# A change to a kernel

A Trainium2 kernel in Tile. Each change is traced through the code before it is run; then its result is given, and at the end why.

## The reference

~~~python
import jax, jax.numpy as jnp
from jax import lax
import numpy as np
D_MODEL = 1024
BATCH = 1
SEQ = 2048
DEPTH = 1
GLA_HEADS = 4
GLA_WIDTH = 512
GLA_DV = GLA_WIDTH // GLA_HEADS
GLA_DK = GLA_DV // 2
GLA_KEY = GLA_HEADS * GLA_DK
GATE_RANK = 16
GATE_NORMALIZER = 16.0
GLA_CHUNK = 64
SG_GROUPS = 4
SG_WIDTH = 512
SG_CH = SG_WIDTH // SG_GROUPS
SG_CHUNK = 128
MIX_WIDTH = GLA_WIDTH + SG_WIDTH
D_FF = -(-8 * D_MODEL // (3 * 256)) * 256
NORM_EPS = 1e-5
W_Q = GLA_KEY
W_K = GLA_KEY
W_V = GLA_WIDTH
W_GLR = GATE_RANK
W_GOUT = GLA_WIDTH
W_SU = SG_WIDTH
W_SV = SG_WIDTH
IN_COLS = W_Q + W_K + W_V + W_GLR + W_GOUT + W_SU + W_SV
SPLITS = (W_Q,
          W_Q + W_K,
          W_Q + W_K + W_V,
          W_Q + W_K + W_V + W_GLR,
          W_Q + W_K + W_V + W_GLR + W_GOUT,
          W_Q + W_K + W_V + W_GLR + W_GOUT + W_SU)
kernel_name = "gla_sgu_parallel_hybrid_block"
def rms_norm(x, w):
    xf = x.astype(jnp.float32)
    y = xf * lax.rsqrt(jnp.mean(xf * xf, axis=-1, keepdims=True) + NORM_EPS)
    return (y * w.astype(jnp.float32)).astype(x.dtype)
def layer_norm(x, w, b):
    xf = x.astype(jnp.float32)
    mu = jnp.mean(xf, axis=-1, keepdims=True)
    var = jnp.mean(jnp.square(xf - mu), axis=-1, keepdims=True)
    y = (xf - mu) * lax.rsqrt(var + NORM_EPS)
    return (y * w.astype(jnp.float32) + b.astype(jnp.float32)).astype(x.dtype)
def gla_chunked(q, k, v, log_a):
    B, T, H, DK = q.shape
    DV = v.shape[-1]
    C = GLA_CHUNK
    N = T // C
    def blk(t):
        return t.reshape(B, N, C, H, t.shape[-1])
    q, k, v, log_a = blk(q), blk(k), blk(v), blk(log_a)
    b = jnp.cumsum(log_a, axis=2)
    b_last = b[:, :, -1:]
    q_dec = q * jnp.exp(b)
    k_inv = k * jnp.exp(-b)
    k_end = k * jnp.exp(b_last - b)
    scores = jnp.einsum('bnihd,bnjhd->bnhij', q_dec, k_inv)
    causal = jnp.tril(jnp.ones((C, C), dtype=bool))
    scores = jnp.where(causal, scores, jnp.zeros((), scores.dtype))
    o_intra = jnp.einsum('bnhij,bnjhe->bnihe', scores, v)
    u = jnp.einsum('bnjhd,bnjhe->nbhde', k_end, v)
    decay = jnp.moveaxis(jnp.exp(b_last[:, :, 0]), 1, 0)
    def step(state, inp):
        d, un = inp
        return d[..., None] * state + un, state
    s0 = jnp.zeros((B, H, DK, DV), q.dtype)
    _, s_prev = lax.scan(step, s0, (decay, u))
    o_inter = jnp.einsum('bnihd,nbhde->bnihe', q_dec, s_prev)
    return (o_intra + o_inter).reshape(B, T, H, DV)
def spatial_gate(u, v, ln_w, ln_b, w_s, b_s):
    B, T, G, Cc = v.shape
    N = T // SG_CHUNK
    v = layer_norm(v, ln_w, ln_b).reshape(B, N, SG_CHUNK, G, Cc)
    causal = jnp.tril(jnp.ones((SG_CHUNK, SG_CHUNK), dtype=bool))
    w = jnp.where(causal, w_s, jnp.zeros((), w_s.dtype))
    mixed = jnp.einsum('gts,bnsgc->bntgc', w, v) + jnp.transpose(b_s)[None, None, :, :, None]
    return u * mixed.reshape(B, T, G, Cc)
def setup_inputs(seed: int = 0) -> dict:
    key = jax.random.key(seed)
    ks = jax.random.split(key, 20)
    f32 = jnp.float32
    def nrm(k, shape, scale):
        return jax.random.normal(k, shape, f32) * scale
    return {
        "x": jax.random.normal(ks[0], (BATCH, SEQ, D_MODEL), f32),
        "norm1_w": 1.0 + nrm(ks[1], (DEPTH, D_MODEL), 0.02),
        "w_in": nrm(ks[2], (DEPTH, D_MODEL, IN_COLS), D_MODEL ** -0.5),
        "w_gate_up": nrm(ks[3], (DEPTH, GATE_RANK, GLA_KEY), GATE_RANK ** -0.5),
        "b_gate_up": nrm(ks[4], (DEPTH, GLA_KEY), 0.1),
        "gla_norm_w": 1.0 + nrm(ks[5], (DEPTH, GLA_DV), 0.02),
        "sg_ln_w": 1.0 + nrm(ks[6], (DEPTH, SG_GROUPS, SG_CH), 0.02),
        "sg_ln_b": nrm(ks[7], (DEPTH, SG_GROUPS, SG_CH), 0.02),
        "sg_w_s": nrm(ks[8], (DEPTH, SG_GROUPS, SG_CHUNK, SG_CHUNK), SG_CHUNK ** -0.5),
        "sg_b_s": 1.0 + nrm(ks[9], (DEPTH, SG_GROUPS, SG_CHUNK), 0.02),
        "w_out": nrm(ks[10], (DEPTH, MIX_WIDTH, D_MODEL), MIX_WIDTH ** -0.5),
        "norm2_w": 1.0 + nrm(ks[11], (DEPTH, D_MODEL), 0.02),
        "w_ffn_gate": nrm(ks[12], (DEPTH, D_MODEL, D_FF), D_MODEL ** -0.5),
        "w_ffn_up": nrm(ks[13], (DEPTH, D_MODEL, D_FF), D_MODEL ** -0.5),
        "w_ffn_down": nrm(ks[14], (DEPTH, D_FF, D_MODEL), D_FF ** -0.5),
        "final_norm_w": 1.0 + nrm(ks[15], (D_MODEL,), 0.02),
    }
def reference(x, norm1_w, w_in, w_gate_up, b_gate_up, gla_norm_w, sg_ln_w, sg_ln_b,
              sg_w_s, sg_b_s, w_out, norm2_w, w_ffn_gate, w_ffn_up, w_ffn_down,
              final_norm_w):
    B, T, _ = x.shape
    f32 = jnp.float32
    h = x
    for l in range(DEPTH):
        n = rms_norm(h, norm1_w[l])
        z = jnp.einsum('btd,dc->btc', n, w_in[l])
        q, k, v, g_lr, g_out, su, sv = jnp.split(z, SPLITS, axis=-1)
        qh = q.reshape(B, T, GLA_HEADS, GLA_DK).astype(f32) * (GLA_DK ** -0.5)
        kh = k.reshape(B, T, GLA_HEADS, GLA_DK).astype(f32)
        vh = v.reshape(B, T, GLA_HEADS, GLA_DV).astype(f32)
        gk = jnp.einsum('btr,rk->btk', g_lr, w_gate_up[l]) + b_gate_up[l]
        log_a = (jax.nn.log_sigmoid(gk.astype(f32)) / GATE_NORMALIZER).reshape(B, T, GLA_HEADS, GLA_DK)
        o = gla_chunked(qh, kh, vh, log_a)
        o = rms_norm(o, gla_norm_w[l]) * jax.nn.silu(g_out.reshape(B, T, GLA_HEADS, GLA_DV).astype(f32))
        o_gla = o.reshape(B, T, GLA_WIDTH).astype(x.dtype)
        su = jax.nn.gelu(su, approximate=False).reshape(B, T, SG_GROUPS, SG_CH)
        sv = jax.nn.gelu(sv, approximate=False).reshape(B, T, SG_GROUPS, SG_CH)
        o_sg = spatial_gate(su, sv, sg_ln_w[l], sg_ln_b[l], sg_w_s[l], sg_b_s[l]).reshape(B, T, SG_WIDTH)
        mix = jnp.concatenate([o_gla, o_sg], axis=-1)
        h = h + jnp.einsum('btc,cd->btd', mix, w_out[l])
        n2 = rms_norm(h, norm2_w[l])
        a = jnp.einsum('btd,df->btf', n2, w_ffn_gate[l])
        bu = jnp.einsum('btd,df->btf', n2, w_ffn_up[l])
        h = h + jnp.einsum('btf,fd->btd', jax.nn.silu(a) * bu, w_ffn_down[l])
    return rms_norm(h, final_norm_w)
_first_inputs = setup_inputs
def setup_inputs(seed=0):
    import zlib
    import numpy as np
    out = dict(_first_inputs(seed))
    spreads = {}
    factors = {'b_gate_up': 3.391,
     'gla_norm_w': 6.367,
     'sg_ln_w': 8.0,
     'sg_ln_b': 8.0,
     'sg_b_s': 7.039,
     'norm2_w': 4.461,
     'final_norm_w': 2.863}
    for name, (base, spread) in spreads.items():
        noise = np.random.default_rng([zlib.crc32(name.encode()), seed]).standard_normal(out[name].shape)
        drawn = base * np.exp(spread * noise) if base else spread * noise
        out[name] = __import__('jax').numpy.asarray(drawn.astype(out[name].dtype))
    for name, factor in factors.items():
        out[name] = (out[name] * factor).astype(out[name].dtype)
    return out
_narrow_inputs = setup_inputs
def setup_inputs(seed=0):
    out = dict(_narrow_inputs(seed))
    wider = {'gla_norm_w': 3.64, 'sg_ln_w': 4.49, 'sg_ln_b': 4.52, 'sg_b_s': 3.78, 'final_norm_w': 3.22}
    for name, times in wider.items():
        mean = out[name].mean()
        out[name] = (mean + times * (out[name] - mean)).astype(out[name].dtype)
    return out
_drawn_inputs = setup_inputs
def setup_inputs(seed=0):
    import zlib
    import numpy as np
    out = dict(_drawn_inputs(seed))
    spreads = {}
    factors = {}
    for name, (base, spread) in spreads.items():
        noise = np.random.default_rng([zlib.crc32(name.encode()), seed]).standard_normal(out[name].shape)
        drawn = base * np.exp(spread * noise) if base else spread * noise
        out[name] = __import__('jax').numpy.asarray(drawn.astype(out[name].dtype))
    for name, factor in factors.items():
        out[name] = (out[name] * factor).astype(out[name].dtype)
    return out
~~~

## The kernel

This version passes the check below. Lines that stand in the diff are not repeated here, as marked.

~~~python
from contextlib import ExitStack
import concourse.bass as bass
import concourse.tile as tile
from concourse import mybir
from concourse.masks import make_identity
from concourse._compat import with_exitstack
F32 = mybir.dt.float32
F32R = mybir.dt.float32r
I32 = mybir.dt.int32
BF16 = mybir.dt.bfloat16
AF = mybir.ActivationFunctionType
ALU = mybir.AluOpType
P = 128
D = 1024
T = 2048
NB = 512
TT = NB // P
KD = D // P
HEADS = 4
DK = 64
DV = 128
RANK = 16
# ... lines 23 to 29 stand in the diff
def hybrid_block(ctx, tc, x, norm1_w, w_in, w_gate_up, b_gate_up, gla_norm_w, sg_ln_w, sg_ln_b,
                 sg_w_s, sg_b_s, w_out, norm2_w, w_ffn_gate, w_ffn_up, w_ffn_down, final_norm_w, out):
    nc = tc.nc
# ... lines 33 to 43 stand in the diff
    def ps():
# ... lines 45 to 110 stand in the diff
    def load_w(srcs, a, b):
        raw = view(rawp, F32, "raw", a, b)
        o = 0
        for s in srcs:
            nc.sync.dma_start(raw[:, :, o:o + s.shape[2]], s)
            o += s.shape[2]
# ... lines 117 to 124 stand in the diff
        nc.tensor.matmul(o, lhsT=lh, rhs=rl, start=False, stop=False)
        nc.tensor.matmul(o, lhsT=lh, rhs=rh, start=False, stop=last)
    def rsq(dst, ss, n, k):
        nc.vector.tensor_scalar(dst, ss, 1.0 / n, EPS, ALU.mult, ALU.add)
        nc.gpsimd.tensor_tensor(dst, dst, half[:, :k], ALU.pow)
    def row_rstd(src):
        junk = tp.tile([P, D], BF16, name="junk", tag="tp")
        st = sm.tile([P, 2], F32, name="st")
        nc.scalar.activation(junk, src, AF.Square, accum_out=st[:, 0:1])
        rsq(st[:, 1:2], st[:, 0:1], D, 1)
# ... lines 135 to 353 stand in the diff
def kernel(**inputs):
    import numpy as _np
    import concourse.bacc as _bacc
    import concourse.tile as _tile
    from concourse import mybir as _mybir
    from concourse.bass_utils import run_bass_kernel_spmd as _run
    nc = _bacc.Bacc("TRN2", target_bir_lowering=False, num_devices=1)
    arrays, args = {}, []
    for name in _INS:
        a = _np.ascontiguousarray(inputs[name])
        arrays[f"in_{name}_dram"] = a
        args.append(nc.dram_tensor(f"in_{name}_dram", a.shape, _mybir.dt.from_np(a.dtype), kind="ExternalInput").ap())
    for i, (shape, dtype) in enumerate(_OUTS):
        dt = _mybir.dt.from_np(_np.dtype(dtype))
        args.append(nc.dram_tensor(f"out_{i}_dram", shape, dt, kind="ExternalOutput").ap())
    with _tile.TileContext(nc) as tc:
        hybrid_block(tc, *args)
    r = _run(nc, [arrays], core_ids=[0])
    got = tuple(r.results[0][f"out_{i}_dram"] for i in range(len(_OUTS)))
    return got[0]
~~~

## The check

Each version is built for the chip and then run in the instruction-level simulator with its race detector on. The run must end, and the outputs must be finite and agree with the reference within bounds. A version can fail by a data race, a semaphore race, a deadlock, NaN or inf, wrong values, a read of memory that it has not written, or a refusal by the build. The simulator fills memory that was never written with NaN and refuses most reads of bytes that still belong to an earlier tile. Tile gives a tile its slot at its first write; tiles of one tag take their slots in the order in which the code first writes them, while other ready work may be reordered; a deadlock over slots is found when the kernel is built.

## Change 1, to the kernel above

~~~diff
--- before.py
+++ after.py
@@ -23,7 +23,7 @@
 CH = 64
 DFF = 2816
 NF = DFF // P
-FH = NF // 2
+FCH = (8, 8, 6)
 EPS = 1e-5
 C_V, C_GLR, C_GOUT, C_SU, C_SV = 512, 1024, 1040, 1552, 2064
 @with_exitstack
@@ -33,11 +33,10 @@
     x2, o2 = x[0], out[0]
     w_in, w_out, w_g, w_u, w_d = w_in[0], w_out[0], w_ffn_gate[0], w_ffn_up[0], w_ffn_down[0]
     const = ctx.enter_context(tc.tile_pool(name="const", bufs=1))
-    big = ctx.enter_context(tc.tile_pool(name="big", bufs=11))
-    xp = ctx.enter_context(tc.tile_pool(name="xp", bufs=4))
-    gp = ctx.enter_context(tc.tile_pool(name="gp", bufs=1))
-    rawp = ctx.enter_context(tc.tile_pool(name="rawp", bufs=3))
+    big = ctx.enter_context(tc.tile_pool(name="big", bufs=14))
+    rawp = ctx.enter_context(tc.tile_pool(name="rawp", bufs=2))
     wp = ctx.enter_context(tc.tile_pool(name="wp", bufs=4))
+    xsp = ctx.enter_context(tc.tile_pool(name="xsp", bufs=2))
     tp = ctx.enter_context(tc.tile_pool(name="tp", bufs=5))
     sm = ctx.enter_context(tc.tile_pool(name="sm", bufs=4))
     psp = ctx.enter_context(tc.tile_pool(name="psp", bufs=8, space=bass.MemoryType.PSUM))
@@ -45,66 +44,33 @@
         return psp.tile([P, 512], F32, name="ps", tag="ps")
     def bigt(dt, name):
         return big.tile([P, 4, 512], dt, name=name, tag="big")
+    def tpt(name, dt=F32):
+        return tp.tile([P, 512], dt, name=name, tag="tp")
     def f32(ap):
         return ap.bitcast(F32)
+    bg = []
+    def tick():
+        for g in list(bg):
+            if next(g, bg) is bg:
+                bg.remove(g)
+    def finish(g):
+        while g in bg:
+            if next(g, bg) is bg:
+                bg.remove(g)
+    def start(g):
+        bg.append(g)
+        return g
+    half = const.tile([P, 4], F32, name="half")
+    nc.vector.memset(half, -0.5)
     ident = const.tile([P, P], F32, name="ident")
     make_identity(nc, ident)
-    NV = 8 + 8 + 2 + 4
-    vecs = const.tile([NV, P], F32, name="vecs")
-    nc.sync.dma_start(vecs[0:8], norm1_w.rearrange("o (t p) -> (o t) p", p=P))
-    nc.sync.dma_start(vecs[8:16], norm2_w.rearrange("o (t p) -> (o t) p", p=P))
-    nc.sync.dma_start(vecs[16:18], b_gate_up.rearrange("o (t p) -> (o t) p", p=P))
-    nc.sync.dma_start(vecs[18:22], sg_ln_w[0])
-    pv = ps()
-    nc.tensor.transpose(pv[:, :NV], vecs, ident[:NV, :NV])
-    cols = const.tile([P, NV], F32, name="cols")
-    nc.vector.tensor_copy(cols, pv[:, :NV])
-    n1c, n2c, bgc, lnwc = cols[:, 0:8], cols[:, 8:16], cols[:, 16:18], cols[:, 18:22]
-    fw = const.tile([P, D], F32, name="fw")
-    nc.sync.dma_start(fw, final_norm_w.partition_broadcast(P))
-    gnw = const.tile([P, DV], F32, name="gnw")
-    nc.sync.dma_start(gnw, gla_norm_w[0].partition_broadcast(P))
-    wup = const.tile([RANK, 2 * P], F32, name="wup")
-    nc.sync.dma_start(wup, w_gate_up[0])
-    half = const.tile([P, 4], F32, name="half")
-    nc.vector.memset(half, -0.5)
-    zeros = const.tile([P, P], F32, name="zeros")
-    nc.vector.memset(zeros, 0.0)
-    carry = const.tile([P, NB // CH, CH], F32, name="carry")
-    nc.vector.memset(carry, 1.0)
-    nc.vector.memset(carry[:, :, 0:1], 0.0)
-    ones = const.tile([P, P], F32, name="ones")
-    nc.vector.memset(ones, 1.0)
-    keep = const.tile([P, P], F32, name="keep")
-    nc.gpsimd.affine_select(keep, ones, [[1, P]], ALU.is_ge, 0.0, base=0, channel_multiplier=-1)
-    nc.vector.memset(keep[0:CH, CH:P], 0.0)
-    keep_i = keep.bitcast(I32)
-    wsT = const.tile([P, 4, P], F32, name="wsT")
-    sgb = const.tile([P, 4, P], F32, name="sgb")
-    lnb_bc = tp.tile([P, 4, P], F32, name="lnb_bc", tag="tp")
-    bs_bc = tp.tile([1, 4, P], F32, name="bs_bc", tag="tp")
-    nc.sync.dma_start(lnb_bc, sg_ln_b[0].partition_broadcast(P))
-    nc.sync.dma_start(bs_bc, sg_b_s[0].unsqueeze(0))
-    for g in range(4):
-        wraw = tp.tile([P, 512], F32, name="wraw", tag="tp")
-        nc.sync.dma_start(wraw[:, :P], sg_w_s[0, g])
-        nc.gpsimd.affine_select(wraw[:, P:2 * P], wraw[:, :P], [[-1, P]], ALU.is_ge, 0.0, base=0, channel_multiplier=1)
-        pw = ps()
-        nc.tensor.transpose(pw[:, :P], wraw[:, P:2 * P], ident)
-        nc.vector.tensor_copy(wsT[:, g, :], pw[:, :P])
-        pb = ps()
-        nc.tensor.matmul(pb[:, :P], lhsT=lnb_bc[:, g, :], rhs=wsT[:, g, :], start=True, stop=False)
-        nc.tensor.matmul(pb[:, :P], lhsT=ones[0:1, :], rhs=bs_bc[:, g, :], start=False, stop=True)
-        nc.vector.tensor_copy(sgb[:, g, :], pb[:, :P])
-    state = const.tile([P, 2, DV], F32, name="state0")
-    nc.vector.memset(state, 0.0)
-    def split(hi, lo, src, scale=None):
-        if scale is None:
-            nc.scalar.copy(hi, src)
-            nc.vector.tensor_tensor(lo, src, f32(hi), ALU.subtract)
-        else:
-            nc.scalar.activation(hi, src, AF.Copy, scale=scale)
-            nc.vector.scalar_tensor_tensor(lo, src, scale, f32(hi), ALU.mult, ALU.subtract)
+    def row_const(w, n, name):
+        t = const.tile([P, n], F32, name=name)
+        nc.sync.dma_start(t, w.partition_broadcast(P))
+        return t
+    def split(hi, lo, src):
+        nc.scalar.copy(hi, src)
+        nc.vector.tensor_tensor(lo, src, f32(hi), ALU.subtract)
     def view(pool, dt, name, a, b):
         t = pool.tile([P, 1024], dt, name=name, tag=name)
         return t[:, :a * b].rearrange("p (a b) -> p a b", b=b)
@@ -117,8 +83,6 @@
         hi, lo = view(wp, F32R, "whi", a, b), view(wp, F32R, "wlo", a, b)
         split(hi, lo, raw)
         return hi, lo
-    def stat_w(w, c0):
-        return load_w([w[:, c0:c0 + P].rearrange("(k p) c -> p k c", p=P)], KD, P)
     def mm3(o, l, r, first, last):
         (lh, ll), (rh, rl) = l, r
         nc.tensor.matmul(o, lhsT=ll, rhs=rh, start=first, stop=False)
@@ -135,219 +99,369 @@
         return st[:, 1:2]
     class Act:
         def __init__(self, nk, name):
+            self.nk = nk
             n = (nk + 3) // 4
             self.hi = [bigt(F32R, f"{name}h{i}") for i in range(n)]
             self.lo = [bigt(F32R, f"{name}l{i}") for i in range(n)]
         def __call__(self, k, a=0, b=NB):
             return self.hi[k // 4][:, k % 4, a:b], self.lo[k // 4][:, k % 4, a:b]
-    def norm_T(xs_src, wcol, name):
-        xs = [bigt(F32, f"{name}xs{i}") for i in range(2)]
-        xv = [xs[t // 2].rearrange("p a b -> p (a b)")[:, (t % 2) * D:(t % 2 + 1) * D] for t in range(TT)]
+        def put(self, i, t, src):
+            s = slice(t * P, (t + 1) * P)
+            split(self.hi[i][:, :, s], self.lo[i][:, :, s], src.rearrange("p (a b) -> p a b", b=P))
+    def row_tiles(u):
+        return [u[t // 2].rearrange("p a b -> p (a b)")[:, (t % 2) * D:(t % 2 + 1) * D] for t in range(TT)]
+    def norm_prep(src, w):
+        xs = xsp.tile([P, D], F32, name="xs")
+        nc.vector.scalar_tensor_tensor(xs, src, row_rstd(src), w, ALU.mult, ALU.mult)
+        return xs
+    def norm_put(res, t, xs):
+        for i in range(2):
+            pt = ps()
+            for k in range(4):
+                nc.tensor.transpose(pt[:, k * P:(k + 1) * P], xs[:, (4 * i + k) * P:(4 * i + k + 1) * P], ident)
+            res.put(i, t, pt)
+    def dma_x(blk):
+        hx = row_tiles([bigt(F32, f"hx{i}") for i in range(2)])
         for t in range(TT):
-            r = row_rstd(xs_src[t])
-            nc.vector.tensor_scalar(xv[t], xs_src[t], r, None, ALU.mult)
-        res = Act(KD, name)
-        for k in range(KD):
-            pt = ps()
+            r = blk * NB + t * P
+            nc.sync.dma_start(hx[t], x2[r:r + P, :])
+        return hx
+    def norm1(hx, nT):
+        xs = norm_prep(hx[0], n1w)
+        for t in range(TT):
+            nxt = norm_prep(hx[t + 1], n1w) if t + 1 < TT else None
+            yield
+            norm_put(nT, t, xs)
+            xs = nxt
+    def tok_group(w, col_list, act, ks=2, order=None, outer=False, done=None, before=None):
+        n = sum(c for _, c in col_list)
+        order = order or list(range(0, act.nk, ks))
+        acc = [None] * TT
+        def load(k0):
+            kk = min(ks, act.nk - k0)
+            return load_w([w[k0 * P:(k0 + kk) * P, c0:c0 + c].rearrange("(k p) c -> p k c", p=P) for c0, c in col_list], kk, n)
+        def products(t, k0, hi, lo):
+            if acc[t] is None:
+                acc[t] = ps()
+            for j in range(hi.shape[1]):
+                mm3(acc[t][:, :n], act(k0 + j, t * P, (t + 1) * P), (hi[:, j, :], lo[:, j, :]),
+                    k0 == order[0] and j == 0, k0 == order[-1] and j == hi.shape[1] - 1)
+        if outer:
+            ws = [load(k0) for k0 in order]
             for t in range(TT):
-                nc.tensor.transpose(pt[:, t * P:(t + 1) * P], xv[t][:, k * P:(k + 1) * P], ident)
-            h, l = res(k)
-            split(h, l, pt, scale=wcol[:, k:k + 1])
-        return res
+                for k0, (hi, lo) in zip(order, ws):
+                    products(t, k0, hi, lo)
+                done(t, acc[t])
+                tick()
+        else:
+            for k0 in order:
+                if before and k0 in before:
+                    finish(before[k0])
+                hi, lo = load(k0)
+                for t in range(TT):
+                    products(t, k0, hi, lo)
+                    if k0 == order[-1]:
+                        done(t, acc[t])
+                tick()
+    def col_load(w, c0):
+        return [load_w([w[k0 * P:(k0 + 4) * P, c0:c0 + 2 * P].rearrange("(k p) c -> p k c", p=P)], 4, 2 * P) for k0 in (0, 4)]
+    def col_pair(ws, act, a=0, b=NB):
+        acc = [ps(), ps()]
+        for i, (hi, lo) in enumerate(ws):
+            for k in range(4):
+                for c in range(2):
+                    cs = slice(c * P, (c + 1) * P)
+                    mm3(acc[c][:, :b - a], (hi[:, k, cs], lo[:, k, cs]), act(4 * i + k, a, b), i + k == 0, i == 1 and k == 3)
+            tick()
+        return acc
+    hx = dma_x(0)
+    n1w = row_const(norm1_w[0], D, "n1w")
+    nT = Act(KD, "nT")
+    for _ in norm1(hx, nT):
+        pass
+    n2w = row_const(norm2_w[0], D, "n2w")
+    fw = row_const(final_norm_w, D, "fw")
+    gnw = row_const(gla_norm_w[0], DV, "gnw")
+    carry = const.tile([P, NB // CH, CH], F32, name="carry")
+    nc.vector.memset(carry, 1.0)
+    nc.vector.memset(carry[:, :, 0:1], 0.0)
+    ones = const.tile([P, P], F32, name="ones")
+    nc.vector.memset(ones, 1.0)
+    keep = const.tile([P, P], F32, name="keep")
+    nc.gpsimd.affine_select(keep, ones, [[1, P]], ALU.is_ge, 0.0, base=0, channel_multiplier=-1)
+    nc.vector.memset(keep[0:CH, CH:P], 0.0)
+    keep_i = keep.bitcast(I32)
+    state = const.tile([P, 2, DV], F32, name="state0")
+    nc.vector.memset(state, 0.0)
+    LR = 96
+    wup = const.tile([LR, 2 * P], F32R, name="wup")
+    glr = const.tile([P, 2, LR], F32, name="glr")
+    wsT = const.tile([P, 4, P], F32, name="wsT")
+    sgb = const.tile([P, 4, P], F32, name="sgb")
+    cols = const.tile([P, 6], F32, name="cols")
+    bgc, lnwc = cols[:, 0:2], cols[:, 2:6]
+    def constants():
+        nc.gpsimd.memset(glr, 0.0)
+        wraw = tpt("wupraw")
+        nc.gpsimd.memset(wraw[:LR, :2 * P], 0.0)
+        for r in range(3):
+            nc.sync.dma_start(wraw[32 * r:32 * r + RANK, :2 * P], w_gate_up[0])
+        nc.scalar.copy(wup, wraw[:LR, :2 * P])
+        nc.vector.tensor_tensor(wup[64:LR], wraw[64:LR, :2 * P], f32(wup[64:LR]), ALU.subtract)
+        vecs = sm.tile([6, P], F32, name="vecs", bufs=1)
+        nc.sync.dma_start(vecs[0:2], b_gate_up.rearrange("o (t p) -> (o t) p", p=P))
+        nc.sync.dma_start(vecs[2:6], sg_ln_w[0])
+        lnb_bc = tp.tile([P, 4, P], F32, name="lnb_bc", tag="tp")
+        bs_bc = tp.tile([1, 4, P], F32, name="bs_bc", tag="tp")
+        nc.sync.dma_start(lnb_bc, sg_ln_b[0].partition_broadcast(P))
+        nc.sync.dma_start(bs_bc, sg_b_s[0].unsqueeze(0))
+        raws = []
+        for i in range(2):
+            wraw = tpt("wraw").rearrange("p (a b) -> p a b", b=P)
+            for j in range(2):
+                nc.sync.dma_start(wraw[:, 2 * j], sg_w_s[0, 2 * i + j])
+                nc.gpsimd.affine_select(wraw[:, 2 * j + 1], wraw[:, 2 * j], [[-1, P]], ALU.is_ge, 0.0, base=0, channel_multiplier=1)
+                raws.append(wraw[:, 2 * j + 1])
+        yield
+        pv = ps()
+        nc.tensor.transpose(pv[:, :6], vecs, ident[:6, :6])
+        nc.vector.tensor_copy(cols, pv[:, :6])
+        pw = ps()
+        for g in range(4):
+            nc.tensor.transpose(pw[:, g * P:(g + 1) * P], raws[g], ident)
+        nc.vector.tensor_copy(wsT, pw.rearrange("p (a b) -> p a b", b=P))
+        yield
+        pb = ps()
+        for g in range(4):
+            o = pb[:, g * P:(g + 1) * P]
+            nc.tensor.matmul(o, lhsT=lnb_bc[:, g, :], rhs=wsT[:, g, :], start=True, stop=False)
+            nc.tensor.matmul(o, lhsT=ones[0:1, :], rhs=bs_bc[:, g, :], start=False, stop=True)
+        nc.vector.tensor_copy(sgb, pb.rearrange("p (a b) -> p a b", b=P))
+    start(constants())
     for blk in range(T // NB):
-        r0 = blk * NB
-        hx = []
-        for t in range(TT):
-            xt = xp.tile([P, D], F32, name="xt", tag="xt")
-            nc.sync.dma_start(xt, x2[r0 + t * P:r0 + (t + 1) * P, :])
-            hx.append(xt)
-        nT = norm_T(hx, n1c, "nT")
-        def tok_group(cols_list, nk=KD, w=w_in, act=nT, ks=2):
-            n = sum(c for _, c in cols_list)
-            acc = [ps() for _ in range(TT)]
-            for k0 in range(0, nk, ks):
-                kk = min(ks, nk - k0)
-                hi, lo = load_w([w[k0 * P:(k0 + kk) * P, c0:c0 + c].rearrange("(k p) c -> p k c", p=P) for c0, c in cols_list], kk, n)
-                for j in range(kk):
-                    k = k0 + j
-                    for t in range(TT):
-                        mm3(acc[t][:, :n], act(k, t * P, (t + 1) * P), (hi[:, j, :], lo[:, j, :]), k == 0, k == nk - 1)
-            return acc
-        def col_tile(w, c0, act):
-            hi, lo = stat_w(w, c0)
-            acc = ps()
-            for k in range(KD):
-                mm3(acc, (hi[:, k, :], lo[:, k, :]), act(k), k == 0, k == KD - 1)
-            return acc
         sv = bigt(F32, "sv")
-        glrT = tp.tile([P, 512], F32, name="glrT", tag="tp")
-        acc = tok_group([(C_SV, 256), (C_GLR, RANK)])
-        pg = ps()
-        for t in range(TT):
-            glr = sm.tile([P, RANK], F32, name="glr")
-            nc.vector.tensor_copy(glr, acc[t][:, 256:256 + RANK])
-            nc.scalar.activation(sv[:, t, 0:256], acc[t][:, 0:256], AF.Gelu)
-            nc.tensor.transpose(pg[:RANK, t * P:(t + 1) * P], glr, ident)
-        nc.vector.tensor_copy(glrT[:RANK], pg[:RANK])
-        eb = gp.tile([P, 2, NB], F32, name="eb")
-        ei = gp.tile([P, 2, NB], F32, name="ei")
-        ee = gp.tile([P, 2, NB], F32, name="ee")
-        dec = gp.tile([P, 2, NB // CH], F32, name="dec", bufs=2)
+        glrT = tp.tile([LR, NB], F32R, name="glrT", tag="tp")
+        def first_done(t, acc):
+            g = glr[:, t % 2]
+            hi = sm.tile([P, RANK], F32R, name="glrhi")
+            nc.scalar.copy(hi, acc[:, 256:256 + RANK])
+            nc.vector.tensor_copy(g[:, 0:RANK], f32(hi))
+            nc.vector.tensor_copy(g[:, 64:64 + RANK], f32(hi))
+            nc.vector.tensor_tensor(g[:, 32:32 + RANK], acc[:, 256:256 + RANK], f32(hi), ALU.subtract)
+            nc.scalar.activation(sv[:, t, 0:256], acc[:, 0:256], AF.Gelu)
+            start(glr_put(t, g))
+        def glr_put(t, g):
+            yield
+            pg = ps()
+            nc.tensor.transpose(pg[:LR, :P], g, ident)
+            nc.vector.tensor_copy(glrT[:, t * P:(t + 1) * P], pg[:LR, :P])
+        tok_group(w_in, [(C_SV, 256), (C_GLR, RANK)], nT, ks=3, outer=True, done=first_done)
+        eu = bigt(F32, "eu")
+        eu2 = bigt(F32, "eu2")
+        eb, ei, ee = eu[:, 0:2], eu[:, 2:4], eu2[:, 0:2]
+        kend = eu2[:, 2:4].rearrange("p a (c b) -> p (a c) b", b=2 * P).rearrange("p t (a b) -> p t a b", b=P)
+        dec = sm.tile([P, 2, NB // CH], F32, name="dec", bufs=2)
+        def decay():
+            yield
+            pks = [ps(), ps()]
+            for p in range(2):
+                nc.tensor.matmul(pks[p], lhsT=wup[:, p * P:(p + 1) * P], rhs=glrT, start=True, stop=True)
+            for p in range(2):
+                pk = pks[p]
+                b = bgc[:, p:p + 1]
+                ab, la, bc = tpt("ab"), tpt("la"), tpt("bc")
+                nc.scalar.activation(ab, pk, AF.Abs, bias=b)
+                nc.vector.tensor_scalar(la, pk, b, 0.0, ALU.add, ALU.min)
+                nc.scalar.activation(ab, ab, AF.Exp, scale=-1.0)
+                nc.scalar.activation(ab, ab, AF.Ln, bias=1.0)
+                nc.vector.tensor_tensor(la, la, ab, ALU.subtract)
+                nc.vector.tensor_tensor_scan(bc, carry.rearrange("p c t -> p (c t)"), la, 0.0, ALU.mult, ALU.add)
+                bc3 = bc.rearrange("p (c t) -> p c t", t=CH)
+                nc.vector.tensor_tensor(la.rearrange("p (c t) -> p c t", t=CH), bc3[:, :, CH - 1:CH].to_broadcast([P, NB // CH, CH]), bc3, ALU.subtract)
+                nc.scalar.activation(eb[:, p, :], bc, AF.Exp, scale=1.0 / 16.0)
+                nc.scalar.activation(ei[:, p, :], bc, AF.Exp, scale=-1.0 / 16.0)
+                nc.scalar.activation(ee[:, p, :], la, AF.Exp, scale=1.0 / 16.0)
+                nc.vector.tensor_copy(dec[:, p, :], eb[:, p, :].rearrange("p (c t) -> p c t", t=CH)[:, :, CH - 1])
+        g_dec = start(decay())
+        ak = col_pair(col_load(w_in, 256), nT)
+        finish(g_dec)
         for p in range(2):
-            pk = ps()
-            nc.tensor.matmul(pk, lhsT=wup[:, p * P:(p + 1) * P], rhs=glrT[:RANK], start=True, stop=True)
-            b = bgc[:, p:p + 1]
-            ab = tp.tile([P, 512], F32, name="ab", tag="tp")
-            la = tp.tile([P, 512], F32, name="la", tag="tp")
-            bc = tp.tile([P, 512], F32, name="bc", tag="tp")
-            nc.scalar.activation(ab, pk, AF.Abs, bias=b)
-            nc.vector.tensor_scalar(la, pk, b, 0.0, ALU.add, ALU.min)
-            nc.scalar.activation(ab, ab, AF.Exp, scale=-1.0)
-            nc.scalar.activation(ab, ab, AF.Ln, bias=1.0)
-            nc.vector.tensor_tensor(la, la, ab, ALU.subtract)
-            nc.vector.tensor_tensor_scan(bc, carry.rearrange("p c t -> p (c t)"), la, 0.0, ALU.mult, ALU.add)
-            bc3 = bc.rearrange("p (c t) -> p c t", t=CH)
-            nc.vector.tensor_tensor(la.rearrange("p (c t) -> p c t", t=CH), bc3[:, :, CH - 1:CH].to_broadcast([P, NB // CH, CH]), bc3, ALU.subtract)
-            nc.scalar.activation(eb[:, p, :], bc, AF.Exp, scale=1.0 / 16.0)
-            nc.scalar.activation(ei[:, p, :], bc, AF.Exp, scale=-1.0 / 16.0)
-            nc.scalar.activation(ee[:, p, :], la, AF.Exp, scale=1.0 / 16.0)
-            nc.vector.tensor_copy(dec[:, p, :], eb[:, p, :].rearrange("p (c t) -> p c t", t=CH)[:, :, CH - 1])
+            nc.vector.tensor_tensor(ei[:, p, :], ak[p], ei[:, p, :], ALU.mult)
+            nc.vector.tensor_tensor(ee[:, p, :], ak[p], ee[:, p, :], ALU.mult)
+        aq = col_pair(col_load(w_in, 0), nT)
         for p in range(2):
-            acc = col_tile(w_in, 256 + p * P, nT)
-            nc.vector.tensor_tensor(ei[:, p, :], acc, ei[:, p, :], ALU.mult)
-            nc.vector.tensor_tensor(ee[:, p, :], acc, ee[:, p, :], ALU.mult)
-        for p in range(2):
-            acc = col_tile(w_in, p * P, nT)
-            nc.vector.scalar_tensor_tensor(eb[:, p, :], acc, DK ** -0.5, eb[:, p, :], ALU.mult, ALU.mult)
+            nc.vector.scalar_tensor_tensor(eb[:, p, :], aq[p], DK ** -0.5, eb[:, p, :], ALU.mult, ALU.mult)
         qd, kinv = eb, ei
-        kend = gp.tile([P, TT, 2, P], F32, name="kend")
-        for t in range(TT):
-            pt = ps()
-            for p in range(2):
-                nc.tensor.transpose(pt[:, p * P:(p + 1) * P], ee[:, p, t * P:(t + 1) * P], ident)
-            nc.vector.tensor_copy(kend[:, t], pt[:, :2 * P].rearrange("p (a b) -> p a b", b=P))
         v = bigt(F32, "v")
-        acc = tok_group([(C_V, 512)])
-        for t in range(TT):
-            nc.scalar.copy(v[:, t, :], acc[t])
+        def kend_put():
+            for t in range(TT):
+                pt = ps()
+                for p in range(2):
+                    nc.tensor.transpose(pt[:, p * P:(p + 1) * P], ee[:, p, t * P:(t + 1) * P], ident)
+                nc.vector.tensor_copy(kend[:, t], pt[:, :2 * P].rearrange("p (a b) -> p a b", b=P))
+                yield
+        g_kend = start(kend_put())
+        tok_group(w_in, [(C_V, 512)], nT, done=lambda t, acc: nc.scalar.copy(v[:, t, :], acc))
+        finish(g_kend)
         states = []
-        scs = []
-        for t in range(TT):
-            pu = [ps(), ps()]
-            for c in range(2):
-                rows = slice(c * CH, (c + 1) * CH)
+        scu = bigt(F32, "scu")
+        scs = [scu[:, t].rearrange("p (h a b) -> p h a b", a=2, b=P) for t in range(TT)]
+        nc.gpsimd.memset(scu, 0.0)
+        def chunks(state):
+            for t in range(TT):
+                pu = [ps(), ps()]
+                for c in range(2):
+                    rows = slice(c * CH, (c + 1) * CH)
+                    for h in range(HEADS):
+                        p, hh = h // 2, h % 2
+                        nc.tensor.matmul(pu[c][hh * DK:(hh + 1) * DK, p * DV:(p + 1) * DV],
+                                         lhsT=kend[rows, t, p, hh * DK:(hh + 1) * DK],
+                                         rhs=v[rows, t, h * DV:(h + 1) * DV], start=True, stop=True)
+                for c in range(2):
+                    states.append(state)
+                    new = sm.tile([P, 2, DV], F32, name="state", tag="state", bufs=2 * TT + 1)
+                    for p in range(2):
+                        nc.vector.scalar_tensor_tensor(new[:, p, :], state[:, p, :], dec[:, p, 2 * t + c:2 * t + c + 1],
+                                                       pu[c][:, p * DV:(p + 1) * DV], ALU.mult, ALU.add)
+                    state = new
+                for hh in range(2):
+                    pq = ps()
+                    for p in range(2):
+                        nc.tensor.matmul(pq[:, p * P:(p + 1) * P],
+                                         lhsT=kinv[hh * DK:(hh + 1) * DK, p, t * P:(t + 1) * P],
+                                         rhs=qd[hh * DK:(hh + 1) * DK, p, t * P:(t + 1) * P], start=True, stop=True)
+                    nc.vector.copy_predicated(scs[t][:, hh], keep_i.unsqueeze(1).to_broadcast([P, 2, P]),
+                                              pq[:, :2 * P].rearrange("p (a b) -> p a b", b=P))
+                yield
+            states.append(state)
+        g_chunks = start(chunks(state))
+        tok_group(w_in, [(C_SV + 256, 256)], nT, ks=4,
+                  done=lambda t, acc: nc.scalar.activation(sv[:, t, 256:512], acc[:, :256], AF.Gelu))
+        def sv_norm():
+            for t in range(TT):
+                st = sm.tile([P, 4, 6], F32, name="bst")
+                mv = sm.tile([P, 4, 2], F32, name="mv")
+                rs = sm.tile([P, 4], F32, name="rs")
+                for g in range(4):
+                    nc.vector.bn_stats(st[:, g, :], sv[:, t, g * P:(g + 1) * P])
+                    nc.vector.bn_aggr(mv[:, g, :], st[:, g, :])
+                rsq(rs, mv[:, :, 1], 1, 4)
+                for g in range(4):
+                    sl = sv[:, t, g * P:(g + 1) * P]
+                    nc.vector.tensor_scalar(sl, sl, mv[:, g, 0:1], rs[:, g:g + 1], ALU.subtract, ALU.mult)
+                yield
+        g_svn = start(sv_norm())
+        gw = bigt(F32, "gw")
+        def gate_done(t, acc):
+            nc.scalar.activation(gw[:, t, :], acc, AF.Silu)
+            g3 = gw[:, t, :].rearrange("p (h e) -> p h e", e=DV)
+            nc.gpsimd.tensor_tensor(g3, g3, gnw.unsqueeze(1).to_broadcast([P, HEADS, DV]), ALU.mult)
+        tok_group(w_in, [(C_GOUT, 512)], nT, done=gate_done)
+        finish(g_chunks)
+        finish(g_svn)
+        state = states.pop()
+        mixT = Act(KD, "mixT")
+        def attend():
+            oms = []
+            for t in range(TT + 2):
+                if t >= 2:
+                    pt = ps()
+                    for h in range(HEADS):
+                        nc.tensor.transpose(pt[:, h * P:(h + 1) * P], oms[t - 2][:, h * DV:(h + 1) * DV], ident)
+                    mixT.put(0, t - 2, pt)
+                if t >= TT:
+                    yield
+                    continue
+                ss = sm.tile([P, HEADS], F32, name="ss")
+                om, sq = tpt("om"), tpt("sq")
+                oms.append(om)
+                pos = [ps(), ps()]
+                for hh in range(2):
+                    for p in range(2):
+                        h = 2 * p + hh
+                        o = pos[hh][:, p * DV:(p + 1) * DV]
+                        nc.tensor.matmul(o, lhsT=scs[t][:, hh, p, :], rhs=v[:, t, h * DV:(h + 1) * DV], start=True, stop=False)
+                        for c in range(2):
+                            nc.tensor.matmul(o[c * CH:(c + 1) * CH],
+                                             lhsT=qd[hh * DK:(hh + 1) * DK, p, t * P + c * CH:t * P + (c + 1) * CH],
+                                             rhs=states[2 * t + c][hh * DK:(hh + 1) * DK, p, :], start=False, stop=True)
                 for h in range(HEADS):
                     p, hh = h // 2, h % 2
-                    nc.tensor.matmul(pu[c][hh * DK:(hh + 1) * DK, p * DV:(p + 1) * DV],
-                                     lhsT=kend[rows, t, p, hh * DK:(hh + 1) * DK],
-                                     rhs=v[rows, t, h * DV:(h + 1) * DV], start=True, stop=True)
+                    nc.scalar.activation(sq[:, :DV], pos[hh][:, p * DV:(p + 1) * DV], AF.Square, accum_out=ss[:, h:h + 1])
+                rsq(ss, ss, DV, HEADS)
+                for h in range(HEADS):
+                    p, hh = h // 2, h % 2
+                    nc.vector.scalar_tensor_tensor(om[:, h * DV:(h + 1) * DV], pos[hh][:, p * DV:(p + 1) * DV], ss[:, h:h + 1],
+                                                   gw[:, t, h * DV:(h + 1) * DV], ALU.mult, ALU.mult)
+                yield
+        g_att = start(attend())
+        def gate_pair(i, acc):
+            sus = []
             for c in range(2):
-                states.append(state)
-                new = sm.tile([P, 2, DV], F32, name="state", tag="state", bufs=2 * TT + 1)
-                for p in range(2):
-                    nc.vector.scalar_tensor_tensor(new[:, p, :], state[:, p, :], dec[:, p, 2 * t + c:2 * t + c + 1],
-                                                   pu[c][:, p * DV:(p + 1) * DV], ALU.mult, ALU.add)
-                state = new
-            sc = tp.tile([P, 2, 2, P], F32, name="sc", tag="sc", bufs=4)
-            nc.gpsimd.memset(sc, 0.0)
-            for hh in range(2):
-                pq = ps()
-                for p in range(2):
-                    nc.tensor.matmul(pq[:, p * P:(p + 1) * P],
-                                     lhsT=kinv[hh * DK:(hh + 1) * DK, p, t * P:(t + 1) * P],
-                                     rhs=qd[hh * DK:(hh + 1) * DK, p, t * P:(t + 1) * P], start=True, stop=True)
-                nc.vector.copy_predicated(sc[:, hh], keep_i.unsqueeze(1).to_broadcast([P, 2, P]),
-                                          pq[:, :2 * P].rearrange("p (a b) -> p a b", b=P))
-            scs.append(sc)
-        gw = bigt(F32, "gw")
-        acc = tok_group([(C_GOUT, 512)])
-        for t in range(TT):
-            nc.scalar.activation(gw[:, t, :], acc[t], AF.Silu)
-            g3 = gw[:, t, :].rearrange("p (h e) -> p h e", e=DV)
-            nc.gpsimd.tensor_tensor(g3, g3, gnw.unsqueeze(1).to_broadcast([P, HEADS, DV]), ALU.mult)
-        mixT = Act(KD, "mixT")
-        for t in range(TT):
-            sc = scs[t]
-            ss = sm.tile([P, HEADS], F32, name="ss")
-            om = tp.tile([P, 512], F32, name="om", tag="tp")
-            sq = tp.tile([P, DV], F32, name="sq", tag="tp")
-            pos = [ps(), ps()]
-            for hh in range(2):
-                for p in range(2):
-                    h = 2 * p + hh
-                    o = pos[hh][:, p * DV:(p + 1) * DV]
-                    nc.tensor.matmul(o, lhsT=sc[:, hh, p, :], rhs=v[:, t, h * DV:(h + 1) * DV], start=True, stop=False)
+                su = tpt("su")
+                nc.scalar.activation(su, acc[c], AF.Gelu)
+                sus.append(su)
+            for c in range(2):
+                g = 2 * i + c
+                pm = ps()
+                for t in range(TT):
+                    nc.tensor.matmul(pm[:, t * P:(t + 1) * P], lhsT=sv[:, t, g * P:(g + 1) * P], rhs=wsT[:, g, :], start=True, stop=True)
+                mx = tpt("mx")
+                nc.vector.scalar_tensor_tensor(mx.rearrange("p (t i) -> p t i", i=P), pm.rearrange("p (t i) -> p t i", i=P),
+                                               lnwc[:, g:g + 1], sgb[:, g, :].unsqueeze(1).to_broadcast([P, TT, P]), ALU.mult, ALU.add)
+                nc.vector.tensor_tensor(mx, mx, sus[c], ALU.mult)
+                h, l = mixT(4 + g)
+                split(h, l, mx)
+        for i in range(2):
+            gate_pair(i, col_pair(col_load(w_in, C_SU + i * 2 * P), nT))
+        n2T = Act(KD, "n2T")
+        def residual(dh, acc, t):
+            sl = hx[t][:, dh * 512:(dh + 1) * 512]
+            nc.vector.tensor_tensor(sl, acc, sl, ALU.add)
+        def norm2_put(t, xs):
+            yield
+            norm_put(n2T, t, xs)
+        def out_done(t, acc):
+            residual(1, acc, t)
+            start(norm2_put(t, norm_prep(hx[t], n2w)))
+        tok_group(w_out, [(0, 512)], mixT, order=[4, 6, 0, 2], before={0: g_att}, done=lambda t, acc: residual(0, acc, t))
+        tok_group(w_out, [(512, 512)], mixT, outer=True, done=out_done)
+        f0 = 0
+        for nf in FCH:
+            last = f0 + nf == NF
+            act = Act(nf, "act")
+            if last and blk + 1 < T // NB:
+                hx_next = dma_x(blk + 1)
+            for f in range(0, nf, 2):
+                c0 = (f0 + f) * P
+                parts = ((0, 256), (256, 512)) if f0 + f == 0 else ((0, 512),)
+                wg, wu = col_load(w_g, c0), col_load(w_u, c0)
+                for a, b in parts:
+                    pg = col_pair(wg, n2T, a, b)
+                    sg = [tpt("sg"), tpt("sg")]
                     for c in range(2):
-                        nc.tensor.matmul(o[c * CH:(c + 1) * CH],
-                                         lhsT=qd[hh * DK:(hh + 1) * DK, p, t * P + c * CH:t * P + (c + 1) * CH],
-                                         rhs=states[2 * t + c][hh * DK:(hh + 1) * DK, p, :], start=False, stop=True)
-            for h in range(HEADS):
-                p, hh = h // 2, h % 2
-                nc.scalar.activation(sq, pos[hh][:, p * DV:(p + 1) * DV], AF.Square, accum_out=ss[:, h:h + 1])
-            rsq(ss, ss, DV, HEADS)
-            for h in range(HEADS):
-                p, hh = h // 2, h % 2
-                nc.vector.scalar_tensor_tensor(om[:, h * DV:(h + 1) * DV], pos[hh][:, p * DV:(p + 1) * DV], ss[:, h:h + 1],
-                                               gw[:, t, h * DV:(h + 1) * DV], ALU.mult, ALU.mult)
-            pt = ps()
-            for h in range(HEADS):
-                nc.tensor.transpose(pt[:, h * P:(h + 1) * P], om[:, h * DV:(h + 1) * DV], ident)
-            split(mixT.hi[0][:, :, t * P:(t + 1) * P], mixT.lo[0][:, :, t * P:(t + 1) * P],
-                  pt.rearrange("p (a b) -> p a b", b=P))
-        acc = tok_group([(C_SV + 256, 256)], ks=4)
-        for t in range(TT):
-            nc.scalar.activation(sv[:, t, 256:512], acc[t][:, :256], AF.Gelu)
-        for t in range(TT):
-            st = sm.tile([P, 4, 6], F32, name="bst")
-            mv = sm.tile([P, 4, 2], F32, name="mv")
-            rs = sm.tile([P, 4], F32, name="rs")
-            for g in range(4):
-                nc.vector.bn_stats(st[:, g, :], sv[:, t, g * P:(g + 1) * P])
-                nc.vector.bn_aggr(mv[:, g, :], st[:, g, :])
-            rsq(rs, mv[:, :, 1], 1, 4)
-            for g in range(4):
-                sl = sv[:, t, g * P:(g + 1) * P]
-                nc.vector.tensor_scalar(sl, sl, mv[:, g, 0:1], rs[:, g:g + 1], ALU.subtract, ALU.mult)
-        for g in range(4):
-            acc = col_tile(w_in, C_SU + g * P, nT)
-            su = tp.tile([P, 512], F32, name="su", tag="tp")
-            nc.scalar.activation(su, acc, AF.Gelu)
-            pm = ps()
-            for t in range(TT):
-                nc.tensor.matmul(pm[:, t * P:(t + 1) * P], lhsT=sv[:, t, g * P:(g + 1) * P], rhs=wsT[:, g, :], start=True, stop=True)
-            mx = tp.tile([P, 512], F32, name="mx", tag="tp")
-            nc.vector.scalar_tensor_tensor(mx.rearrange("p (t i) -> p t i", i=P), pm.rearrange("p (t i) -> p t i", i=P),
-                                           lnwc[:, g:g + 1], sgb[:, g, :].unsqueeze(1).to_broadcast([P, TT, P]), ALU.mult, ALU.add)
-            nc.vector.tensor_tensor(mx, mx, su, ALU.mult)
-            h, l = mixT(4 + g)
-            split(h, l, mx)
-        for dh in range(2):
-            acc = tok_group([(dh * 512, 512)], w=w_out, act=mixT)
-            for t in range(TT):
-                sl = hx[t][:, dh * 512:(dh + 1) * 512]
-                nc.vector.tensor_tensor(sl, acc[t], sl, ALU.add)
-        n2T = norm_T(hx, n2c, "n2T")
-        for fh in range(2):
-            act = Act(FH, "act")
-            for f in range(FH):
-                c0 = (fh * FH + f) * P
-                pg = col_tile(w_g, c0, n2T)
-                sg = tp.tile([P, 512], F32, name="sg", tag="tp")
-                nc.scalar.activation(sg, pg, AF.Silu)
-                pu = col_tile(w_u, c0, n2T)
-                nc.vector.tensor_tensor(sg, pu, sg, ALU.mult)
-                h, l = act(f)
-                split(h, l, sg)
-            wdh = w_d[fh * FH * P:(fh + 1) * FH * P, :]
-            for dh in range(2):
-                acc = tok_group([(dh * 512, 512)], nk=FH, w=wdh, act=act)
-                for t in range(TT):
-                    sl = hx[t][:, dh * 512:(dh + 1) * 512]
-                    nc.vector.tensor_tensor(sl, acc[t], sl, ALU.add)
-        for t in range(TT):
-            r = row_rstd(hx[t])
-            nc.vector.scalar_tensor_tensor(hx[t], hx[t], r, fw, ALU.mult, ALU.mult)
-            nc.sync.dma_start(o2[r0 + t * P:r0 + (t + 1) * P, :], hx[t])
+                        nc.scalar.activation(sg[c][:, :b - a], pg[c][:, :b - a], AF.Silu)
+                    pu = col_pair(wu, n2T, a, b)
+                    for c in range(2):
+                        nc.vector.tensor_tensor(sg[c][:, :b - a], pu[c][:, :b - a], sg[c][:, :b - a], ALU.mult)
+                        h, l = act(f + c, a, b)
+                        split(h, l, sg[c][:, :b - a])
+            if last and blk + 1 < T // NB:
+                nT_next = Act(KD, "nT")
+                g_n1 = start(norm1(hx_next, nT_next))
+            wdh = w_d[f0 * P:(f0 + nf) * P, :]
+            tok_group(wdh, [(0, 512)], act, done=lambda t, acc: residual(0, acc, t))
+            def down_done(t, acc):
+                residual(1, acc, t)
+                if last:
+                    nc.vector.scalar_tensor_tensor(hx[t], hx[t], row_rstd(hx[t]), fw, ALU.mult, ALU.mult)
+                    r = blk * NB + t * P
+                    nc.sync.dma_start(o2[r:r + P, :], hx[t])
+            tok_group(wdh, [(512, 512)], act, outer=last, done=down_done)
+            f0 += nf
+        if blk + 1 < T // NB:
+            finish(g_n1)
+            hx, nT = hx_next, nT_next
 _INS = ['x', 'norm1_w', 'w_in', 'w_gate_up', 'b_gate_up', 'gla_norm_w', 'sg_ln_w', 'sg_ln_b', 'sg_w_s', 'sg_b_s',
         'w_out', 'norm2_w', 'w_ffn_gate', 'w_ffn_up', 'w_ffn_down', 'final_norm_w']
 _OUTS = [((1, 2048, 1024), 'float32')]
~~~

### Trace

1. Hunks in order.
- `FH` becomes `FCH = (8, 8, 6)`.
- Pools: `big` 14, `rawp` 2, new `xsp` 2, with `xp` and `gp` gone.
- The helpers `bg`, `tick`, `finish` and `start` drive generators.
- Early constants move into the generator `constants()`. `glr` becomes a constant tile of two 96-wide halves.
- `norm_T` becomes `norm_prep`/`norm_put`. `tok_group` gains `outer`, `done` and `before`, and `col_tile` becomes `col_pair`.
- The block body is rebuilt: gate, decay, chunks, attention, spatial gate, out projection, and an FFN in three parts with the next block's norm overlapped.

2. Does SBUF hold it?
- `big` 14*8192 = 114688; `rawp` 8192; `wp` 2 tags*4*4096 = 32768; `xsp` 8192; `tp` 5*2048 = 10240.
- Constants: `n1w`, `n2w`, `fw` 12288; `carry` 2048; `wsT` and `sgb` 4096; `wup` 1024; `glr` 768; `state0` 1024; `ident`, `gnw`, `ones`, `keep` 2048; `half` and `cols` about 64. Sum 23360.
- `sm`: nine states 9216, `vecs` 512, small ones about 1300, near 11000.
- The total is about 208450 bytes. The Trainium skill, on SBUF, gives about 208 KiB usable, 212992 bytes. It fits by about 4.5 KB.

3. Do the weight views fit? `ks=3` with 272 columns uses 816 of 1024. The order is 0, 3, 6 with `kk` 3, 3, 2. `col_load` uses 4*256 = 1024. `outer` holds three or four sets against `wp` of 4, so nothing waits on itself.

4. Does `big` deadlock near `mixT`?
- Live before attention: `hx` 2, `nT` 4, `sv`, `eu`, `v`, `scu`, `gw` = 11. `eu2` is done after `finish(g_chunks)`.
- `attend` steps 0 and 1 run in the first `col_pair`'s ticks and write no `mixT`. `gate_pair(0)` then writes `mixT` hi1 and lo1, giving 13.
- Step 2 comes at the first tick of the second `col_pair`, after its last reads of `nT.hi[0]` and `nT.lo[0]`. Those are released, so hi0 and lo0 find slots.
- FFN: `n2T` 4, `hx` 2, `act` 4, plus the previous `act` 4 = 14. In the last part `hx_next` adds 2 and waits only for earlier matmuls. `nT_next` comes after the last read of `n2T`. No cycle.

5. `tp` has 5 slots.
- `constants()` holds `wupraw`, `lnb_bc`, `bs_bc` and two `wraw`, exactly 5. `glrT` is first written on the second tick, after the `wraw` transposes in the same tick and with `wupraw` read on the first.
- Attention holds two `om` tiles, and `gate_pair` adds two `su` and one `mx`: 5. The second `mx` follows the first one's last read.

6. PSUM: `tok_group` keeps 4 accumulators and `chunks` takes 4 more, filling 8. The next chunk step reuses banks whose readers were traced earlier. `col_pair` with `attend` uses 2 + 1 + 2. Each `start=True` product in a shared bank finishes its accumulation before the next one starts, so no group loses its bits.

7. Does the three-band product equal the split product? `wup` bands at 0 and 32 hold the high part, and 64 the low. `glr` bands hold high, low, high. The sum is hh + lh + hl, which is right. Band starts 0, 32 and 64 are quadrant starts, and unused columns must be zero. That zero comes only from `nc.gpsimd.memset(glr, 0.0)`.

8. When does that memset run relative to the `glr` writes?
- It is the first line of `constants()`, a generator. `start(constants())` does only `bg.append(g)`, so no line of the body has run. The earlier `for _ in norm1(hx, nT)` loop does not tick.
- Block 0 then calls `tok_group(..., ks=3, outer=True, done=first_done)`. The outer branch loads three sets without ticking. For `t = 0` it forms products, calls `done(t, acc[t])`, and only then `tick()`.
- `first_done(0)` writes bands 0, 32 and 64 of `glr[:, 0]` and appends `glr_put(0, g)`.
- The first tick visits `[constants, glr_put(0)]`. `constants` advances first and emits `nc.gpsimd.memset(glr, 0.0)`, overwriting both halves. `glr_put(0)` then stops at its bare `yield`.

9. Is `glr[:, 0]` rewritten before it is read? `first_done(1)` writes `glr[:, 1]`. The second tick runs `glr_put(0)`, which transposes `glr[:, 0]`: all zeros. `first_done(2)` refills half 0 only afterwards. So `glrT[:, 0:128]` is zero in block 0. Tile's dependencies keep this traced order, so it is neither a race nor a NaN. Tiles 1 to 3 and later blocks are right, as `constants` runs that memset once.

10. Consequence: for tokens 0 to 127, `pk` is 0 and the gate becomes `log_sigmoid(bias)`, with the `g_lr @ w_gate_up` term lost. That term is of order one per channel. Through log-sigmoid/16 and a 64-step cumulative sum it changes `eb`, `ei`, `ee` and `dec` by a noticeable fraction. Scores, states and outputs change; RMS normalisation does not cancel a change that differs by channel. Everything stays finite.

11. Are other constants late? `wup` is written on tick 1, `cols` and `wsT` on tick 2, `sgb` on tick 3. `decay` does its work on a tick of the first `col_pair`, after `glr_put(3)`, which stands before it in `bg`. All are written in time.

12. `n2T`: `norm_put(2)` runs in the last out-projection tick and `norm_put(3)` in the first tick of `col_pair(wg, n2T, 0, 256)`. That pair reads only tokens 0 to 255; part (256, 512) follows both. `xs` has two slots, and `xs` of tile 2 is written after `norm_put(0)`. Closed.

13. `hi1`/`lo1` of `mixT` are read first through `order=[4, 6, 0, 2]`, and `before={0: g_att}` finishes the first half before k = 0. States: 9 slots for 8 new plus the carried one. Closed.

14. Weighing: build, slots and banks appear sound, and no unordered access was found. The late memset is certain on every schedule, since it follows from program order. It should give finite but wrong gates for the first 128 tokens. The remaining doubt is whether the bounds are loose enough to absorb it. The expected failure is wrong values.

Verdict before the run: it gives wrong values (chance of passing: 7 in 100).

### Result

The version gave wrong values.

~~~text
output 0 (1, 2048, 1024): relative error 2.178e-02 (under 2e-2 is asked for); farthest at (0, 98, 78): -3.7079825401306152 for -2.290287494659424
~~~

## Trying a fix

Steps 8 to 10 found this fault: the late `nc.gpsimd.memset(glr, 0.0)` zeroes tile 0's gate inputs. The farthest point, (0, 98, 78), is token 98, inside the lost 0 to 127; the relative error 2.178e-02 just exceeds 2e-2. The clearing must precede `first_done(0)`.

~~~diff
--- before.py
+++ after.py
@@ -201,6 +201,6 @@
     cols = const.tile([P, 6], F32, name="cols")
     bgc, lnwc = cols[:, 0:2], cols[:, 2:6]
+    nc.gpsimd.memset(glr, 0.0)
     def constants():
-        nc.gpsimd.memset(glr, 0.0)
         wraw = tpt("wupraw")
         nc.gpsimd.memset(wraw[:LR, :2 * P], 0.0)
~~~

The memset now stands before block 0, so `first_done(0)` writes its three bands over zeros and `glr_put(0)` transposes real values. The unused columns stay zero. No tile, slot or byte is added, and `constants` keeps its ticks. A second numerical error could hide under 2.178e-02, but the three-band sum and the other constants check out in order, so a pass is likely. Chance of passing: 93 in 100.

The patched version passed the check.

The run confirms in the simulator that clearing `glr` before block 0 brings the output within the bounds; the patched version was not run on a chip. The patch cures the fault, since the zeros now precede `first_done(0)` and the gate values of tile 0 reach `glr_put(0)`. It gives up neither an overlap nor a part of the change. The code shows no second place to mend.

## Why change 1 failed

The rule comes from the code: a Python generator runs nothing until it is advanced, and Tile keeps dependencies in traced order. Before the change, each tile's `glr` was a fresh tile of `RANK` columns that one copy filled whole, so it needed no zeros and no clearing could come late. A chip would run the failing version's order and be wrong too (not run).

The trace in hindsight. The forecast was right, by the real cause: steps 8 and 9 decided it and hold, running `bg` tick by tick from `bg.append(g)` to the zero transpose. Step 7 asks too much in "unused columns must be zero": the rows of `wup` that meet those columns are zero through `nc.gpsimd.memset(wraw[:LR, :2 * P], 0.0)`, so any finite value would do there. They must still be written, since NaN times zero is NaN. The result settles step 14's doubt whether the bounds would absorb the error; they did not, by a small margin. The patched version, which moves the memset and changes nothing else, supports the closings in steps 2 to 6 and 11 to 13 for the simulator only.

To carry over. When setup code moves into a generator that ticks advance, list for each initialising write the tick that emits it and the first write or read of those bytes, and look for direct calls such as `done` that run before the first tick.
